# A change to a kernel

A Trainium2 kernel in Tile. Each change is traced through the code before it is run; then its result is given, and at the end why.

## The inputs

From the reference program:

~~~python
D_MODEL = 1024
BATCH = 1
SEQ = 256
DEPTH = 1
MEM_LEN = 256
CHUNK = 128
SG_GROUPS = 8
SG_GROUP_DIM = 64
SG_WIDTH = SG_GROUPS * SG_GROUP_DIM
MLA_HEADS = 8
MLA_NOPE = 64
MLA_ROPE = 32
MLA_V = 64
MLA_QK = MLA_NOPE + MLA_ROPE
MLA_Q_RANK = 384
MLA_KV_RANK = 256
MLA_WIDTH = MLA_HEADS * MLA_V
MEM_HEADS = 4
MEM_HEAD_DIM = 128
MEM_WIDTH = MEM_HEADS * MEM_HEAD_DIM
N_BRANCH = 3
D_FF = 2816
ROPE_BASE = 10000.0
EPS = 1e-6
Q_BLOCK = 128
NEG = -1e30
COL_U = 0
COL_V = COL_U + SG_WIDTH
COL_CQ = COL_V + SG_WIDTH
COL_CKV = COL_CQ + MLA_Q_RANK
COL_KR = COL_CKV + MLA_KV_RANK
COL_QM = COL_KR + MLA_ROPE
COL_GATE = COL_QM + MEM_WIDTH
IN_COLS = COL_GATE + N_BRANCH * D_MODEL
GRID_W = 64
CTX_LEN = 256
N_MIXERS = 2
CONV_WIDTH = 3
GLA_HEADS = 4
GLA_DK_TOT = D_MODEL // 2
GLA_DV_TOT = D_MODEL
GLA_DK = GLA_DK_TOT // GLA_HEADS
GLA_DV = GLA_DV_TOT // GLA_HEADS
GLA_GATE_RANK = 16
GLA_TAU = 16.0
GLA_CHUNK = 64
D_FF_2 = -(-8 * D_MODEL // (3 * 256)) * 256
N_ADA = 6
def setup_inputs(seed=0):
    out = dict(first_inputs(seed))
    for name, value in second_inputs(seed + 1).items():
        if name != "x":
            out[name + "_2"] = value
    return out
def setup_inputs(seed=0):
    import zlib
    import numpy as np
    out = dict(_drawn_inputs(seed))
    spreads = {}
    factors = {'b_gate': 8.0,
     'sg_ln_g': 28.644,
     'sg_ln_b': 64.0,
     'mla_cq_norm': 8.0,
     'mla_ckv_norm': 8.0,
     'mla_q_norm': 8.0,
     'mla_k_norm': 8.0,
     'mem_norm': 8.0,
     'mem_q_norm': 8.0,
     'mem_k_norm': 8.0,
     'ffn2_norm': 3.046,
     'ada_b_2': 3.959,
     'norm1_g_2': 5.463,
     'norm2_g_2': 64.0,
     'final_g_2': 7.825,
     'sg_b': 5.055}
    for name, (base, spread) in spreads.items():
        noise = np.random.default_rng([zlib.crc32(name.encode()), seed]).standard_normal(out[name].shape)
        drawn = base * np.exp(spread * noise) if base else spread * noise
        out[name] = __import__('jax').numpy.asarray(drawn.astype(out[name].dtype))
    for name, factor in factors.items():
        out[name] = (out[name] * factor).astype(out[name].dtype)
    return out
~~~

## The kernel

This version passes the check below. Parts that the changes do not touch are left out, as marked.

~~~python
from contextlib import ExitStack
import concourse.bass as bass
import concourse.tile as tile
from concourse import mybir
from concourse._compat import with_exitstack
from concourse.masks import make_identity
F32 = mybir.dt.float32
F32R = mybir.dt.float32r
I32 = mybir.dt.int32
AF = mybir.ActivationFunctionType
ALU = mybir.AluOpType
AX = mybir.AxisListType
PSUM = bass.MemoryType.PSUM
T = 256
D = 1024
KD = 8
FF = 2816
KF = 22
EPS = 1e-6
NEG = -1e30
H = 8
QK = 96
MH = 4
ROPE_INV = [
    1.0, 0.56234133, 0.31622776, 0.17782794, 0.1, 0.056234132, 0.031622775, 0.017782794,
    0.01, 0.0056234132, 0.0031622776, 0.0017782794, 0.001, 0.0005623413, 0.00031622776, 0.00017782794,
]
TWO_PI_PARTS = (6.28125, 0.00193023681640625, 5.066394805908203e-06, 3.968374073792802e-09)
_ROUND = 12582912.0
WARM = (9, 9)
class Unit:
    def __init__(self, weights, pe, before=None, uses=()):
        self.weights, self.pe, self.before, self.uses = weights, pe, before, uses
@with_exitstack
def block_kernel(ctx: ExitStack, tc: tile.TileContext, A: dict, out: bass.AP):
    nc = tc.nc
    act = nc.scalar.activation
    tt = nc.vector.tensor_tensor
    stt = nc.vector.scalar_tensor_tensor
    ts = nc.vector.tensor_scalar
    ptt = nc.gpsimd.tensor_tensor
    mm = nc.tensor.matmul
    ADD, SUB, MUL, MAX = ALU.add, ALU.subtract, ALU.mult, ALU.max
    ctx.enter_context(tc.manual_schedule())
    pers = ctx.enter_context(tc.tile_pool(name="pers", bufs=1))
    wp = ctx.enter_context(tc.tile_pool(name="wp", bufs=3))
    sm = ctx.enter_context(tc.tile_pool(name="sm", bufs=2))
    ps = ctx.enter_context(tc.tile_pool(name="ps", bufs=8, space=PSUM))
    def bank(shape):
        return ps.tile(shape, F32, tag="bank", name="bank")
    def small(n, tag, bufs=2):
        return sm.tile([128, n], F32, tag=tag, name=tag, bufs=bufs)
    M = (slice(0, 128), slice(128, 256))
    def wsrc(w, k0, k1, c0, c1):
        return w[128 * k0:128 * k1, c0:c1].rearrange("(k p) f -> p k f", p=128)
    class Weight:
        def __init__(self, src, a, b, gain=None):
            self.src, self.a, self.b, self.gain = src, a, b, gain
        def load(self):
            if self.src is None:
                return
            self.raw = wp.tile([128, self.a, self.b], F32, tag="raw", name="raw")
            nc.sync.dma_start(self.raw, self.src)
        def split(self):
            if self.src is None:
                return
            a = self.a
            self.hi = wp.tile([128, a, self.b], F32R, tag="whi", name="whi")
            self.lo = wp.tile([128, a, self.b], F32R, tag="wlo", name="wlo")
# ... lines 70 to 85 left out
    def mm3(o, sh, sl, mh, ml, start, stop):
        mm(o, sh, mh, start=start, stop=False)
        mm(o, sh, ml, start=False, stop=False)
        mm(o, sl, mh, start=False, stop=stop)
    def kouter(groups, mh, ml, n, ks=None):
        for k in (range(n) if ks is None else ks):
            for p, w, cs in groups:
                mm3(p, w.hi[:, k, cs], w.lo[:, k, cs], mh(k), ml(k), k == 0, k == n - 1)
    def tokmajor(p, sh, sl, w, t, k0, n, cs=slice(None)):
        s = slice(128 * t, 128 * t + 128)
        for k in range(k0, k0 + w.a):
            wh, wl = w.hi[:, k - k0, cs], w.lo[:, k - k0, cs]
            mm(p, sh(k)[:, s], wh, start=(k == 0), stop=False)
            mm(p, sh(k)[:, s], wl, start=False, stop=False)
            mm(p, sl(k)[:, s], wh, start=False, stop=(k == n - 1))
    sides = []
    state = {"split": 0, "load": 0, "real": 0}
    def side(g):
        sides.append(g)
        return g
    def wait(n):
        for _ in range(n):
            yield
    def step_sides():
        for g in list(sides):
            try:
                next(g)
            except StopIteration:
                sides.remove(g)
    def finish(g):
        for _ in g:
            pass
        if g in sides:
            sides.remove(g)
    def loads(n):
        while state["load"] < min(n, len(stream)):
            stream[state["load"]].load()
            state["load"] += 1
    def splits(limit):
        while state["split"] < len(stream):
            w = stream[state["split"]]
            real = isinstance(w, Weight)
            if real and state["real"] >= limit:
                return
            state["split"] += 1
            state["real"] += real
            yield from w.split()
            loads(state["split"] + 3)
    def plan(units):
        real = []
        for n, u in enumerate(units):
            stream.extend(u.weights)
            real.extend(w for w in u.weights if isinstance(w, Weight))
            for w in (*u.weights, *u.uses):
                w.until = n
            u.last = len(real)
        for n, u in enumerate(units):
            u.free = next((i for i, w in enumerate(real) if w.until > n), len(real))
    def run(units):
        for u in units:
# ... lines 146 to 150 left out
            for r in gen:
                if r is not None:
                    post = r
                else:
                    step_sides()
            jobs = [j for j in (splits(u.free + 3), post) if j is not None]
# ... lines 157 to 163 left out
    ident = pers.tile([128, 128], F32, name="ident")
    make_identity(nc, ident)
    ones = pers.tile([128, 128], F32, name="ones")
    nc.vector.memset(ones, 1.0)
    warm = small(1, "warm", 1)
    act(warm, ones[:, 0:1], AF.Silu)
    def rsqrt(dst, ssum, n, scale):
        a, h, t = small(n, "rq_a"), small(n, "rq_h"), small(n, "rq_t")
        i = sm.tile([128, n], I32, tag="rq_i", name="rq_i")
        ts(a, ssum, scale, EPS, op0=MUL, op1=ADD)
        ts(i, a.bitcast(I32), 1, None, op0=ALU.arith_shift_right)
        ts(h, a, -0.5, None, op0=MUL)
        ts(dst.bitcast(I32), i, -1, 0x5F3759DF, op0=MUL, op1=ADD)
        for _ in range(3):
            tt(t, dst, dst, op=MUL)
            tt(t, t, h, op=MUL)
            stt(dst, t, 1.5, dst, op0=ADD, op1=MUL)
    xT = pers.tile([128, KD, T], F32, name="xT")
    NX = T + 2
    X = {}
    def xparts():
        X["h"] = pers.tile([128, KD, NX], F32R, tag="xhi", name="xhi")
        X["l"] = pers.tile([128, KD, NX], F32R, tag="xlo", name="xlo")
    def parts_of(h, l, n=T):
        return (lambda k: h[:, k, 0:n]), (lambda k: l[:, k, 0:n])
    def feed(k, g):
        xk = xT[:, k, :]
        xh, xl = X["h"][:, k, 0:T], X["l"][:, k, 0:T]
        act(xh, xk, AF.Copy, scale=g)
        stt(xl, xk, g, xh.bitcast(F32), op0=MUL, op1=SUB)
        if k == 0:
            X["sq"] = sm.tile([128, T], F32, tag="sqacc", name="sqacc")
            act(X["sq"], xk, AF.Square)
        else:
            sq = sm.tile([128, T], F32, tag="sq", name="sq")
            act(sq, xk, AF.Square)
            ptt(X["sq"], X["sq"], sq, op=ADD)
    def norm_col():
        pc = bank([128, 2])
        for t in range(2):
            mm(pc[:, t:t + 1], X["sq"][:, 128 * t:128 * t + 128], ones[:, 0:1], start=True, stop=True)
        rc = small(2, "rcol")
        rsqrt(rc, pc, 2, 1.0 / D)
        X["rc"] = rc
        X["rw"] = []
        for t in range(2):
            rw = sm.tile([128, 128], F32, tag="rw", name="rw")
            ts(rw, ones, rc[:, t:t + 1], None, op0=MUL)
            X["rw"].append(rw)
    def norm_row(half=False):
        pb = bank([128, T])
        for t in range(2):
            mm(pb[:, 128 * t:128 * t + 128], X["rw"][t], ident, start=True, stop=True)
        X["rb"] = sm.tile([128, T], F32, tag="rb", name="rb", bufs=1)
        act(X["rb"], pb, AF.Copy)
        if half:
            X["rh"] = sm.tile([128, T], F32, tag="rh", name="rh", bufs=1)
            act(X["rh"], pb, AF.Copy, scale=0.5)
    def bc2(ap, n=2):
        return ap.unsqueeze(1).to_broadcast([128, n, T])
    prow = pers.tile([128, 128], F32, name="prow")
    prow2 = pers.tile([40, 128], F32, name="prow2")
    pcol = pers.tile([128, 128], F32, name="pcol")
    pcol2 = pers.tile([128, 40], F32, name="pcol2")
    silc = pers.tile([128, 8], F32, name="silc")
    COL = {}
    at = 0
    VECS = (("mix_norm", 8), ("mem_norm", 8), ("ffn2_norm", 8), ("norm1_g_2", 8), ("norm2_g_2", 8),
# ... lines 232 to 236 left out
    NROW = at
    def load_params():
        for name, n in VECS:
            src = A[name]
            if name == "sg_b":
                src = src[0]
            elif name == "conv_w_2":
                src = src[0].rearrange("t (n p) -> (t n) p", p=128)
            else:
                src = src[0].rearrange("(n p) -> n p", p=128)
            nc.gpsimd.dma_start(prow[COL[name]:COL[name] + n, :], src)
        nc.gpsimd.dma_start(prow2, A["ada_b_2"][0, 0:5120].rearrange("(n p) -> n p", p=128))
    def params():
        pt = bank([128, NROW])
        nc.tensor.transpose(pt, prow[:NROW, :], ident[:NROW, :NROW])
        nc.vector.tensor_copy(pcol[:, 0:NROW], pt)
        pt = bank([128, 40])
        nc.tensor.transpose(pt, prow2, ident[:40, :40])
        nc.vector.tensor_copy(pcol2, pt)
        act(silc, pcol[:, COL["c_2"]:COL["c_2"] + 8], AF.Silu)
    def col(name, i=0):
        return pcol[:, COL[name] + i:COL[name] + i + 1]
    adac = pers.tile([128, 40], F32, name="adac")
    ACC = {}
    class Ada:
        def __init__(self, c, k2):
            self.c, self.k2 = c, k2
        def load(self):
            self.raw = wp.tile([128, 2, 1024], F32, tag="raw", name="araw")
            nc.sync.dma_start(self.raw, wsrc(A["ada_w_2"][0], 2 * self.k2, 2 * self.k2 + 2,
                                             1024 * self.c, 1024 * self.c + 1024))
        def split(self):
            for j in range(2):
                k = 2 * self.k2 + j
                if k == 0:
                    if "done" in ACC:
                        finish(ACC["done"])
                    ACC["a"] = sm.tile([128, 1024], F32, tag="adacc", name="adacc", bufs=1)
                    ts(ACC["a"], self.raw[:, 0, :], silc[:, 0:1], None, op0=MUL)
                else:
                    stt(ACC["a"], self.raw[:, j, :], silc[:, k:k + 1], ACC["a"], op0=MUL, op1=ADD)
                yield
            if self.k2 == 3:
                ACC["done"] = side(self.done())
        def done(self):
            for _ in range(4):
                yield
            acc = ACC["a"]
            if self.c < 5:
                pc = bank([128, 8])
                for j in range(8):
                    mm(pc[:, j:j + 1], acc[:, 128 * j:128 * j + 128], ones[:, 0:1], start=True, stop=True)
                tt(adac[:, 8 * self.c:8 * self.c + 8], pc, pcol2[:, 8 * self.c:8 * self.c + 8], op=ADD)
            else:
                for j in range(2):
                    pb = bank([128, 512])
                    mm(pb, ones, acc[:, 512 * j:512 * j + 512], start=True, stop=True)
                    g2 = ACC["g2b"][:, 512 * j:512 * j + 512]
                    tt(g2, pb, g2, op=ADD)
    g1p = pers.tile([128, 8], F32, name="g1p")
    g2p = pers.tile([128, 8], F32, name="g2p")
    stage = {}
    def open_pool(name, bufs):
        stage[name] = tc.tile_pool(name=name, bufs=bufs)
        return stage[name].__enter__()
    def close_pool(*names):
        for name in names:
            stage.pop(name).__exit__(None, None, None)
    H_ = {}
    def swiglu_post(pg, pu, i, n):
        rr = bc2(X["rb"], n)
        gr = H_["tmp"].tile([128, 2, T], F32, tag="gr", name="gr")[:, 0:n, :]
        tt(gr, pg, rr, op=MUL)
        act(gr, gr, AF.Silu)
        yield
        tt(gr, gr, pu, op=MUL)
        hh, hl = H_["hh"][:, i:i + n, :], H_["hl"][:, i:i + n, :]
        act(hh, gr, AF.Copy)
        yield
        tt(hl, gr, hh.bitcast(F32), op=SUB)
    def open_hid(n):
        def f():
            H_["tmp"] = open_pool("tmp" + n, 2)
            hid = H_["pool"] = open_pool("hid" + n, 1)
            H_["hh"] = hid.tile([128, KF, T], F32R, name="hh")
            H_["hl"] = hid.tile([128, KF, T], F32R, name="hl")
        return f
    def ffn_up_units(w, n, first=None):
        us = []
        banks = {}
        def wt(j):
            return [Weight(wsrc(w, 0, 8, c0 + 256 * j, c0 + 256 * j + 256), 8, 256) for c0 in (0, FF)]
        def pe0(*ws):
            b = [[bank([128, T]) for m in range(2)] for _ in ws]
            banks[0] = b
            kouter([(b[q][m], ws[q], M[m]) for q in range(2) for m in range(2)], *parts_of(X["h"], X["l"]), KD)
            yield
        def post0(pg, pu):
            norm_row(True)
            for m in range(2):
                yield from swiglu_post(banks[0][0][m].unsqueeze(1), banks[0][1][m].unsqueeze(1), m, 1)
            yield from swiglu_post(pg, pu, 2, 2)
        def pe(j, q):
            def f(wt_):
                p = bank([128, 2, T])
                banks[j, q] = p
                for m in range(2):
                    kouter([(p[:, m, :], wt_, M[m])], *parts_of(X["h"], X["l"]), KD)
                    if m == 0:
                        yield
                if j == 1 and q == 0:
                    norm_col()
                elif q == 1:
                    pg = banks.pop((j, 0))
                    yield post0(pg, p) if j == 1 else swiglu_post(pg, p, 2 * j, 2)
            return f
        us.append(first(banks) if first else Unit(wt(0), pe0, before=open_hid(n)))
        for j in range(1, KF // 2):
            for q, wq in enumerate(wt(j)):
                us.append(Unit([wq], pe(j, q)))
        return us
    def ffn_down_units(w, gain, before=None):
        us = []
        banks = {}
        def pe(mp, k0, k1):
            def f(wt_):
                if k0 == 0:
                    banks[mp] = [bank([128, T]) for _ in range(2)]
                hh, hl = H_["hh"], H_["hl"]
                for m in range(2):
                    for k in range(k0, k1):
                        mm3(banks[mp][m], wt_.hi[:, k - k0, M[m]], wt_.lo[:, k - k0, M[m]],
                            hh[:, k, :], hl[:, k, :], k == 0, k == KF - 1)
                    if m == 0:
                        yield
                if k1 == KF:
                    yield post(mp)
            return f
        def post(mp):
            for m in range(2):
                i = 2 * mp + m
                y = H_["tmp"].tile([128, T], F32, tag="y", name="y")
                tt(y, banks[mp][m], X["rh"], op=MUL)
                tt(xT[:, i, :], xT[:, i, :], y, op=ADD)
                feed(i, gain(i))
                yield
        for mp in range(4):
            for k0, k1 in ((0, 8), (8, 16), (16, KF)):
                us.append(Unit([Weight(wsrc(w, k0, k1, 256 * mp, 256 * mp + 256), k1 - k0, 256)], pe(mp, k0, k1),
                               before=before if mp == 0 and k0 == 0 else None))
        return us
    mkT = pers.tile([128, MH, T], F32, name="mkT")
    mv = pers.tile([128, 2, 512], F32, name="mv")
    MEM = {}
    class MemRows:
        def load(self):
            MEM["raw"] = wp.tile([128, 2, D], F32, tag="raw", name="m_tm")
            nc.sync.dma_start(MEM["raw"], A["mem"][0].rearrange("(t p) f -> p t f", p=128))
        def split(self):
            MEM["side"] = side(mem_prep())
            yield
    def mem_prep():
        for _ in range(4):
# ... lines 400 to 402 left out
        mh = mp.tile([128, KD, T], F32R, name="mh")
        ml = mp.tile([128, KD, T], F32R, name="ml")
        MEM["h"], MEM["l"] = mh, ml
        sh = small(4, "msh", 1)
        for q in range(4):
            px = bank([128, 2, T])
            for j in range(2):
                k = 2 * q + j
                for t in range(2):
                    nc.tensor.transpose(px[:, j, 128 * t:128 * t + 128], raw[:, t, 128 * k:128 * k + 128], ident)
            for j in range(2):
                k = 2 * q + j
                act(mh[:, k, :], px[:, j, :], AF.Copy, scale=col("mem_norm", k))
                stt(ml[:, k, :], px[:, j, :], col("mem_norm", k), mh[:, k, :].bitcast(F32), op0=MUL, op1=SUB)
            junk = H_["tmp"].tile([128, 512], F32, tag="gr", name="junk")
            t, c = q // 2, q % 2
            act(junk, raw[:, t, 512 * c:512 * c + 512], AF.Square, accum_out=sh[:, q:q + 1])
            yield
        ss = small(2, "mss")
        s4 = sh.rearrange("p (t c) -> p t c", c=2)
        tt(ss, s4[:, :, 0], s4[:, :, 1], op=ADD)
        MEM["r"] = small(2, "mrm", 1)
        rsqrt(MEM["r"], ss, 2, 1.0 / D)
    def mem_units():
# ... lines 427 to 429 left out
        def pe(c, k0):
            def f(wt_):
                if k0 == 0:
                    if c == 0:
                        finish(MEM["side"])
                    banks[c] = [bank([128, 512]) for _ in range(2)]
                for t in range(2):
                    tokmajor(banks[c][t], lambda k: MEM["h"][:, k, :], lambda k: MEM["l"][:, k, :], wt_, t, k0, KD)
                    if t == 0:
                        yield
                if k0 == 4:
                    yield post(c)
            return f
        def post(c):
# ... lines 444 to 451 left out
            for t in range(2):
                sq = H_["tmp"].tile([128, MH, 128], F32, tag="gr", name="sqk")
# ... lines 454 to 458 left out
            for t in range(2):
                ts(hr[:, 4 * t:4 * t + 4], hr[:, 4 * t:4 * t + 4], rm[:, t:t + 1], None, op0=MUL)
                z = H_["tmp"].tile([128, MH, 128], F32, tag="gr", name="kn")
# ... lines 462 to 466 left out
        def kT_side(kn):
            for _ in range(4):
                yield
            for t in range(2):
                px = bank([128, MH, 128])
                for h in range(MH):
                    nc.tensor.transpose(px[:, h, :], kn[t][:, h, :], ident)
                act(mkT[:, :, 128 * t:128 * t + 128], px, AF.Copy, scale=col("mem_k_norm"))
# ... lines 475 to 478 left out
    MC = {}
    def mix_consts():
        yield
        pos_i = pers.tile([128, 2], I32, name="pos_i")
        nc.gpsimd.dma_start(pos_i, A["positions"].rearrange("o (t p) -> p (o t)", p=128))
        inv = pers.tile([128, 16], F32, name="inv")
        for j in range(16):
            nc.gpsimd.memset(inv[:, j:j + 1], ROPE_INV[j])
        for n, key in (("mla_q_norm", "qg"), ("mla_k_norm", "kg")):
            MC[key] = pers.tile([128, QK], F32, name=key)
            nc.gpsimd.dma_start(MC[key], A[n][0:1, :].to_broadcast([128, QK]))
        mask = MC["mask"] = pers.tile([128, T], F32, name="mask")
        nc.gpsimd.memset(mask, 0.0)
        nc.gpsimd.affine_select(mask[:, 128:T], mask[:, 128:T], pattern=[[-1, 128]], compare_op=ALU.is_ge,
                                fill=NEG, base=0, channel_multiplier=1)
        yield
        yield
        posf = small(2, "posf", 1)
        nc.vector.tensor_copy(posf, pos_i)
        ang = small(32, "ang", 1).rearrange("p (t j) -> p t j", j=16)
        for t in range(2):
            ts(ang[:, t, :], inv, posf[:, t:t + 1], None, op0=MUL)
        turns = small(32, "turns", 1).rearrange("p (t j) -> p t j", j=16)
        ts(turns, ang, 0.15915494309189535, _ROUND, op0=MUL, op1=ADD)
        ts(turns, turns, -_ROUND, None, op0=ADD)
        for part in TWO_PI_PARTS:
            stt(ang, turns, -part, ang, op0=MUL, op1=ADD)
        ts(ang, ang, 3.1415925, -3.1415925, op0=ALU.min, op1=MAX)
        yield
        sin = MC["sin"] = pers.tile([128, 2, 16], F32, name="sin")
        cos = MC["cos"] = pers.tile([128, 2, 16], F32, name="cos")
        act(sin, ang, AF.Sin)
        act(cos, ang, AF.Sin, scale=0.5)
        tt(cos, cos, cos, op=MUL)
        ts(cos, cos, -2.0, 1.0, op0=MUL, op1=ADD)
    def mix_units():
        us = []
        win = A["w_in"][0]
        B = {}
        G = {}
        def w3(shape, dt=F32, name="w3"):
            return B["mx"].tile(shape, dt, tag="w3", name=name, bufs=8)
        def w2(shape, name="w2"):
            return B["mx"].tile(shape, F32, tag="w2", name=name, bufs=6)
        def y4(shape, dt=F32R, name="y4"):
            return B["mx"].tile(shape, dt, tag="y4", name=name, bufs=4)
        def begin():
            B["mx"] = open_pool("mx", 1)
# ... lines 527 to 542 left out
        def lr_post():
# ... lines 544 to 546 left out
            kr = B["kr"] = B["mx"].tile([128, 2, 32], F32, name="kr")
# ... lines 548 to 565 left out
        def lr_T():
            yield from wait(4)
            z = B["lrz"]
            for q, (key, n) in enumerate((("cq", 3), ("ck", 2))):
# ... lines 570 to 579 left out
        def headchain(zs, g, key, after=()):
            hs, hr = small(16, "hs16"), small(16, "hr16")
            for t in range(2):
                sq = w3([128, H, QK], name="sq")
                ptt(sq, zs[t], zs[t], op=MUL)
                yield from wait(2)
                nc.vector.tensor_reduce(hs[:, 8 * t:8 * t + 8], sq, axis=AX.X, op=ADD)
            yield
            rsqrt(hr, hs, 16, 1.0 / QK)
            dst = B[key] = B["mx"].tile([QK, H, T], F32, name=key)
# ... lines 590 to 595 left out
            for t in range(2):
# ... lines 597 to 606 left out
                tt(x2, r[:, 2], r[:, 3], op=ADD)
                yield from wait(3)
                for hp in range(2):
                    px = bank([QK, 4, 128])
# ... lines 611 to 614 left out
        def uq_pe(w0, w1):
            ws = (w0, w1)
            B["uq"] = {}
            for t in range(2):
                for c in range(2):
                    p = B["uq"][t, c] = bank([128, 4, QK])
                    tokmajor(p.rearrange("p h d -> p (h d)"), lambda k: B["cqh"][:, k, :], lambda k: B["cql"][:, k, :],
                             ws[c], t, 0, 3)
                yield
            yield uq_post()
        def uq_post():
            zs = []
            for t in range(2):
                z = w3([128, H, QK], name="qz")
                for c in range(2):
                    act(z[:, 4 * c:4 * c + 4, :], B["uq"][t, c], AF.Copy)
                zs.append(z)
                yield
            B["qside"] = side(headchain(zs, MC["qg"], "qT"))
        def ukv_pe(w):
            B["ukv"] = {}
            for t in range(2):
                for c in range(2):
                    p = B["ukv"][t, c] = bank([128, 4, 128])
                    tokmajor(p.rearrange("p h d -> p (h d)"), lambda k: B["ckh"][:, k, :], lambda k: B["ckl"][:, k, :],
                             w, t, 0, 2, slice(512 * c, 512 * c + 512))
                yield
            yield ukv_post()
        def ukv_post():
            zs = []
            vb = B["vb"] = B["mx"].tile([128, 2, H, 64], F32, name="vb")
# ... lines 646 to 672 left out
        def mq_T(zs):
            yield from wait(4)
            mqT = B["mqT"] = B["mx"].tile([128, MH, T], F32, name="mqT")
            for t in range(2):
                px = bank([128, MH, 128])
                for h in range(MH):
                    nc.tensor.transpose(px[:, h, :], zs[t][:, h, :], ident)
                act(mqT[:, :, 128 * t:128 * t + 128], px, AF.Copy, scale=col("mem_q_norm"))
                yield
        def to_parts(y, yh, yl, t):
            px = bank([128, 4, 128])
            for j in range(4):
                nc.tensor.transpose(px[:, j, :], y[:, 128 * j:128 * j + 128], ident)
            s = slice(128 * t, 128 * t + 128)
            act(yh[:, :, s], px, AF.Copy)
            tt(yl[:, :, s], px, yh[:, :, s].bitcast(F32), op=SUB)
        def v_post():
            uv = B["uv"] = B["mx"].tile([128, 4, 512], F32, tag="m8", name="uv")
            for t in range(2):
                act(uv[:, 2 + t, :], B["v"][t], AF.Gelu, scale=X["rc"][:, t:t + 1])
                yield
            B["sg"] = side(sg_side())
        def u_post():
            for t in range(2):
                act(B["uv"][:, t, :], B["u"][t], AF.Gelu, scale=X["rc"][:, t:t + 1])
                yield
            B["udone"] = True
        def sg_side():
# ... lines 701 to 724 left out
            for t in range(2):
# ... lines 726 to 728 left out
                ptt(vt, vt, lnw[1], op=ADD)
            yield from wait(4)
            for q in range(2):
                px = bank([128, 4, 128])
# ... lines 733 to 749 left out
            for t in range(2):
                ptt(mts[t], mts[t], uv[:, t, :], op=MUL)
            yield from wait(3)
            for t in range(2):
                to_parts(mts[t], yh, yl, t)
                yield
        def gate_unit(b, mp, sig=()):
            def f(wt_):
                p = bank([128, 2, T])
                for m in range(2):
                    kouter([(p[:, m, :], wt_, M[m])], *parts_of(X["h"], X["l"]), KD)
                    if m == 0:
                        yield
                yield post(p)
            def post(p):
                g = G[b, mp] = w3([128, 2, T], name="gate")
                tt(g, p, bc2(X["rb"]), op=MUL)
                yield
                for bb in sig:
                    yield from sigmoids(bb)
            c0 = 2208 + 1024 * b + 256 * mp
            us.append(Unit([Weight(wsrc(win, 0, 8, c0, c0 + 256), 8, 256)], f))
        def sigmoids(b):
            for mp in range(4):
                for m in range(2):
                    act(G[b, mp][:, m, :], G[b, mp][:, m, :], AF.Sigmoid, bias=col("b_gate", 8 * b + 2 * mp + m))
                yield
        def branch_units(b, wname, ykey, need, post2=None, before=None):
            def pe(hf):
                def f(wt_):
                    yh, yl = B[ykey]
                    if hf == 0 and b == 0:
                        B["merged"] = B["mx"].tile([128, KD, T], F32, tag="m8", name="merged")
# ... lines 783 to 822 left out
        def softmax2(e):
            ef = e.rearrange("p h k -> p (h k)")
            px = bank([128, 4, 128])
            for j in range(4):
                nc.tensor.transpose(px[:, j, :], ef[:, 128 * j:128 * j + 128], ident)
            eT = w2([128, 4, 128], "eT")
            act(eT, px, AF.Copy)
            return eT
        def attention(lag=2):
# ... lines 832 to 837 left out
            E, ET, S, O = {}, {}, {}, {}
# ... lines 839 to 887 left out
        def start_attention():
            finish(B["mqside"])
            B["att"] = side(attention())
# ... lines 891 to 913 left out
        def pre_c():
            finish(B["att"])
# ... lines 916 to 918 left out
        def before_c():
            old()
            for b in (2, 1):
                for _ in sigmoids(b):
                    pass
        us[nb].before = before_c
        def merged_parts(mp):
            ks = slice(2 * mp, 2 * mp + 2)
            md = B["merged"][:, ks, :]
            h, l = w3([128, 2, T], F32R, "mh"), w3([128, 2, T], F32R, "ml")
            act(h, md, AF.Copy)
            tt(l, md, h.bitcast(F32), op=SUB)
            O_[mp] = (h, l)
        O_ = {}
# ... lines 933 to 948 left out
        def wo_post(mp, b):
            for m in range(len(b)):
                i = 2 * mp + m
                tt(xT[:, i, :], xT[:, i, :], b[m], op=ADD)
                feed(i, col("ffn2_norm", i))
                yield
# ... lines 955 to 958 left out
    def shift_cols(s0):
        xh, xl = X["h"], X["l"]
        for p in (xh, xl):
            nc.vector.memset(p[:, :, T:NX].bitcast(F32), 0.0)
        sh = adac[:, s0:s0 + 8].unsqueeze(2)
        nc.vector.tensor_copy(xh[:, :, T:T + 1], sh)
        tt(xl[:, :, T:T + 1], sh, xh[:, :, T:T + 1].bitcast(F32), op=SUB)
    def conv_units():
        us = []
        B = {}
# ... lines 969 to 972 left out
            def f(*wts):
                for a, b_ in zip(ws, wts):
                    pass
                if q == 0:
                    loc[i] = [bank([128, NX]) for _ in range(3)]
                p = loc[i]
                hl = parts_of(X["h"], X["l"], NX)
                cs = M[i % 2]
                kouter([(p[q], ws[q], cs)], *hl, KD)
                if q == 2:
                    yield post(i)
            return f
        def first(*ws):
            loc[0] = [bank([128, NX]) for _ in range(3)]
            kouter([(loc[0][q], ws[q], M[0]) for q in range(3)], *parts_of(X["h"], X["l"], NX), KD)
            norm_col()
            yield
        def begin():
            B["tmp"] = open_pool("cvt", 2)
            cv = open_pool("cv", 1)
            B["yh"] = cv.tile([128, KD, T], F32R, name="cyh")
            B["yl"] = cv.tile([128, KD, T], F32R, name="cyl")
        def post(i):
# ... lines 996 to 998 left out
            bb = tmp.tile([128, 3], F32, tag="bb", name="bb")
            for q in range(3):
                act(bb[:, q:q + 1], p[q][:, T:T + 1], AF.Copy)
            t1 = tmp.tile([128, T], F32, tag="t1", name="t1")
            t2 = tmp.tile([128, T], F32, tag="t2", name="t2")
            t3 = tmp.tile([128, T], F32, tag="t3", name="t3")
            cvv = tmp.tile([128, 4, 64], F32, tag="cvv", name="cvv")
# ... lines 1006 to 1023 left out
        def post0():
            norm_row()
            yield from post(0)
# ... lines 1027 to 1037 left out
                        def pe_first(*a, pe1=pe1):
                            for r in pe1(*a):
                                yield r
                            yield post0()
                        u.pe = pe_first
                    us.append(u)
        def out_first(*ws):
            xparts()
            shift_cols(24)
            b = [bank([128, T]) for _ in range(4)]
            kouter([(b[m], ws[m // 2], M[m % 2]) for m in range(4)], *parts_of(B["yh"], B["yl"]), KD)
            yield out_post(b, 0)
        def out_pe(mp):
            def f(wt_):
                b = [bank([128, T]) for _ in range(2)]
                for m in range(2):
                    kouter([(b[m], wt_, M[m])], *parts_of(B["yh"], B["yl"]), KD)
                    if m == 0:
                        yield
                yield out_post(b, 2 * mp)
            return f
        def out_post(b, i0):
            for m, p in enumerate(b):
                i = i0 + m
                stt(xT[:, i, :], p, adac[:, 16 + i:17 + i], xT[:, i, :], op0=MUL, op1=ADD)
                feed(i, g2p[:, i:i + 1])
                yield
# ... lines 1065 to 1070 left out
    def last_units():
# ... lines 1072 to 1074 left out
        def begin():
            F3["tmp"] = open_pool("tmp3", 2)
            hid = open_pool("hid3", 1)
            for n, sh, dt in (("hh", [128, KF, T], F32R), ("hl", [128, KF, T], F32R), ("x4", [128, 2, D], F32),
                              ("fgb", [128, D], F32), ("g2b", [128, D], F32), ("part", [128, 2], F32),
                              ("root", [128, 2], F32)):
                F3[n] = hid.tile(sh, dt, name="f3" + n)
            ACC["g2b"] = F3["g2b"]
            nc.gpsimd.dma_start(F3["fgb"], A["final_g_2"].unsqueeze(0).to_broadcast([128, D]))
            nc.gpsimd.dma_start(F3["g2b"], A["ada_b_2"][0:1, 5120:6144].to_broadcast([128, D]))
        def post(i):
            pg, pu = loc.pop(i)
            tmp, rb = F3["tmp"], X["rb"]
            bb = tmp.tile([128, 2], F32, tag="bb", name="bb")
            act(bb[:, 0:1], pg[:, T:T + 1], AF.Copy)
            act(bb[:, 1:2], pu[:, T:T + 1], AF.Copy)
            gr = tmp.tile([128, T], F32, tag="gr", name="gr")
            ur = tmp.tile([128, T], F32, tag="ur", name="ur")
# ... lines 1093 to 1101 left out
        def first(*ws):
            b = [[bank([128, NX]) for _ in range(2)] for m in range(2)]
            loc[0], loc[1] = b
            kouter([(b[m][q], ws[q], M[m]) for m in range(2) for q in range(2)], *parts_of(X["h"], X["l"], NX), KD)
            norm_col()
            yield
        def tile_unit(i, q, wq):
            def f(*_):
                if q == 0:
                    loc[i] = [bank([128, NX]) for _ in range(2)]
                kouter([(loc[i][q], wq, M[i % 2])], *parts_of(X["h"], X["l"], NX), KD)
                if i == 2 and q == 1:
                    yield post0()
                elif q == 1:
                    yield post(i)
            return f
        def post0():
            norm_row()
            yield from post(0)
            yield from post(1)
            yield from post(2)
        for j in range(KF // 2):
            ws = [Weight(wsrc(w, 0, 8, c0 + 256 * j, c0 + 256 * j + 256), 8, 256) for c0 in (0, FF)]
# ... lines 1125 to 1127 left out
            for m in range(2):
                for q in range(2):
                    us.append(Unit([ws[q]] if m == 0 else [], tile_unit(2 * j + m, q, ws[q]), uses=[ws[q]]))
        def x4_side():
            for q in range(4):
                yield
                t, hf = q // 2, q % 2
                px = bank([128, 4, 128])
                for n in range(4):
                    nc.tensor.transpose(px[:, n, :], xT[:, 4 * hf + n, 128 * t:128 * t + 128], ident)
                act(F3["x4"][:, t, 512 * hf:512 * hf + 512], px.rearrange("p a b -> p (a b)"), AF.Copy)
                yield
        us[12].before = lambda: side(x4_side())
        wd = A["ffn_w_out_2"][0]
        pd = {}
        CH = ((0, 512), (512, 768), (768, 1024))
        ss = small(6, "fss", 1).rearrange("p (t c) -> p t c", c=3)
        def down(ci, k0, k1):
            def f(wt_):
                c0, c1 = CH[ci]
                if k0 == 0:
                    pd[ci] = [bank([128, c1 - c0]) for _ in range(2)]
                for t in range(2):
                    tokmajor(pd[ci][t], lambda k: F3["hh"][:, k, :], lambda k: F3["hl"][:, k, :], wt_, t, k0, KF)
                    if t == 0:
                        yield
                if k1 == KF:
                    yield dpost(ci)
            return f
        def down_last(t, ws):
            def f(*_):
                c0, c1 = CH[-1]
                if ws[0][0] == 0:
                    pd[t, 2] = bank([128, c1 - c0])
                for k0, w in ws:
                    tokmajor(pd[t, 2], lambda k: F3["hh"][:, k, :], lambda k: F3["hl"][:, k, :], w, t, k0, KF)
                    yield
                if ws[-1][0] + ws[-1][1].a == KF:
                    yield finale(t)
            return f
        def dpost_t(p, t, ci):
            c0, c1 = CH[ci]
            xs = F3["x4"][:, t, c0:c1]
            y = F3["tmp"].tile([128, 512], F32, tag="yf", name="yf")[:, 0:c1 - c0]
            tt(y, p, F3["g2b"][:, c0:c1], op=MUL)
            tt(xs, xs, y, op=ADD)
            act(y, xs, AF.Square, accum_out=ss[:, t, ci:ci + 1])
            tt(xs, xs, F3["fgb"][:, c0:c1], op=MUL)
        def dpost(ci):
            for t in range(2):
                dpost_t(pd[ci][t], t, ci)
                yield
            if ci == 1:
                tt(F3["part"], ss[:, :, 0], ss[:, :, 1], op=ADD)
                ts(F3["part"], F3["part"], 1.0 / D, EPS, op0=MUL, op1=ADD)
                act(F3["root"], F3["part"], AF.Sqrt)
        def finale(t):
            part, root = F3["part"][:, t:t + 1], F3["root"][:, t:t + 1]
            dpost_t(pd[t, 2], t, 2)
            s = ss[:, t, 2:3]
            act(root, s, AF.Sqrt, scale=1.0 / D, bias=part)
            v, y = small(1, "fv"), small(1, "fy")
            ts(v, s, 1.0 / D, part, op0=MUL, op1=ADD)
            nc.vector.reciprocal(y, root)
            stt(v, y, v, y, op0=MUL, op1=MUL)
            ts(v, v, -0.5, 1.5, op0=MUL, op1=ADD)
            tt(y, y, v, op=MUL)
            for c0, c1, q in ((0, 320, nc.scalar), (320, 672, nc.sync), (672, 1024, nc.sync)):
                xs = F3["x4"][:, t, c0:c1]
                if q is nc.scalar:
                    act(xs, xs, AF.Copy, scale=y)
                else:
                    ts(xs, xs, y, None, op0=MUL)
                q.dma_start(out[0, 128 * t:128 * t + 128, c0:c1], xs)
            yield
        for ci, (c0, c1) in enumerate(CH):
            st = 4 if c1 - c0 == 512 else 8
            ws = [(k0, Weight(wsrc(wd, k0, min(k0 + st, KF), c0, c1), min(st, KF - k0), c1 - c0))
                  for k0 in range(0, KF, st)]
# ... lines 1207 to 1212 left out
    frow = pers.tile([8, 128], F32, name="frow")
    fcol = pers.tile([128, 8], F32, name="fcol")
    def first_unit(banks):
        w = A["ffn1_w_gu"][0]
        ws = [Weight(None, 8, 256) for _ in range(2)]
        def before():
            open_hid("1")()
            xin = open_pool("xin", 1)
            x_tm = xin.tile([128, 2, D], F32, name="x_tm")
            xparts()
            for wt_ in ws:
                wt_.raw = wp.tile([128, 8, 256], F32, tag="raw", name="raw")
                wt_.hi = wp.tile([128, 8, 256], F32R, tag="whi", name="whi")
                wt_.lo = wp.tile([128, 8, 256], F32R, tag="wlo", name="wlo")
            first = [(x_tm[:, :, 0:256], A["x"][0, :, 0:256].rearrange("(t p) f -> p t f", p=128)),
                     (frow, A["ffn1_norm"][0].rearrange("(n p) -> n p", p=128))]
            for q in range(4):
                if q > 0:
                    cs = slice(256 * q, 256 * q + 256)
                    first.append((x_tm[:, :, cs], A["x"][0, :, cs].rearrange("(t p) f -> p t f", p=128)))
                for wt_, c0 in zip(ws, (0, FF)):
                    first.append((wt_.raw[:, 2 * q:2 * q + 2, :], wsrc(w, 2 * q, 2 * q + 2, c0, c0 + 256)))
            for n, (dst, src) in enumerate(first):
                (nc.sync, nc.scalar)[n % 2].dma_start(dst, src)
            loads(3)
            wu = xin.tile([128, T], F32R, name="wu")
            nc.vector.memset(wu.bitcast(F32), 0.0)
            pw = bank([128, T])
            def keep_warm(n):
                for _ in range(n):
                    mm(pw, wu[:, 0:128], wu, start=True, stop=True)
            keep_warm(WARM[0])
            pt = bank([128, 8])
            nc.tensor.transpose(pt, frow, ident[:8, :8])
            nc.vector.tensor_copy(fcol, pt)
            px = {}
            def tr(q):
                for j in range(2):
                    k = 2 * q + j
                    px[k] = bank([128, T])
                    for t in range(2):
                        nc.tensor.transpose(px[k][:, 128 * t:128 * t + 128], x_tm[:, t, 128 * k:128 * k + 128], ident)
            tr(0)
            keep_warm(WARM[1])
            b = [[bank([128, T]) for m in range(2)] for _ in ws]
            banks[0] = b
            def part(q, i):
                ks = slice(2 * q, 2 * q + 2)
                act(ws[i].hi[:, ks, :], ws[i].raw[:, ks, :], AF.Copy)
                tt(ws[i].lo[:, ks, :], ws[i].raw[:, ks, :], ws[i].hi[:, ks, :].bitcast(F32), op=SUB)
            def xpart(q):
                for j in range(2):
                    k = 2 * q + j
                    xh = X["h"][:, k, 0:T]
                    act(xh, px[k], AF.Copy, scale=fcol[:, k:k + 1])
                    stt(X["l"][:, k, 0:T], px[k], fcol[:, k:k + 1], xh.bitcast(F32), op0=MUL, op1=SUB)
            def squares(q):
                for k in (2 * q, 2 * q + 1):
                    act(xT[:, k, :], px[k], AF.Copy)
                    if k == 0:
                        sq = X["sq"] = sm.tile([128, T], F32, tag="sqacc", name="sqacc")
                    else:
                        sq = sm.tile([128, T], F32, tag="sq", name="sq")
                    ptt(sq, xT[:, k, :], xT[:, k, :], op=MUL)
                    if k > 0:
                        ptt(X["sq"], X["sq"], sq, op=ADD)
            for q in range(4):
                part(q, 0)
                xpart(q)
                for i in range(2):
                    if i == 1:
                        part(q, 1)
                        squares(q)
                        if q < 3:
                            tr(q + 1)
                    kouter([(b[i][m], ws[i], M[m]) for m in range(2)], *parts_of(X["h"], X["l"]), KD,
                           (2 * q, 2 * q + 1))
            close_pool("xin")
            load_params()
        def pe(*_):
            yield
        return Unit(ws, pe, before=before)
    up1 = ffn_up_units(A["ffn1_w_gu"][0], "1", first_unit)
    mem = mem_units()
    dn1 = ffn_down_units(A["ffn1_w_down"][0], lambda i: col("mix_norm", i), before=xparts)
    mix = mix_units()
    up2 = ffn_up_units(A["ffn2_w_gu"][0], "2")
    dn2 = ffn_down_units(A["ffn2_w_down"][0], lambda i: g1p[:, i:i + 1])
    cnv = conv_units()
    fin = last_units()
    up1[7].before = lambda: (params(), side(mix_consts()))
    up1[-6].weights.append(MemRows())
    slots = [up1[n] for n in (12, 14, 16, 18, 20)] + [mem[1]] + dn1[0::2]
    slots += up2[2:18:2]
    for n, u in enumerate(slots):
        u.weights.append(Ada(n // 4, n % 4))
    for k2 in range(4):
        fin[4 * k2 + 8].weights.append(Ada(5, k2))
    def dn2_begin():
        xparts()
        stt(g1p, adac[:, 8:16], 1.0, pcol[:, COL["norm1_g_2"]:COL["norm1_g_2"] + 8], op0=ADD, op1=MUL)
        shift_cols(0)
    dn2[0].before = dn2_begin
    mix_begin = mix[0].before
    mix[0].before = lambda: (close_pool("hid1", "tmp1"), mix_begin())
    up2_begin = up2[0].before
    def to_up2():
        close_pool("mx")
        up2_begin()
    up2[0].before = to_up2
    cnv_begin = cnv[0].before
    cnv[0].before = lambda: (close_pool("hid2", "tmp2"), cnv_begin())
    cout = cnv[-3].pe
    def g2p_first(*ws):
        stt(g2p, adac[:, 32:40], 1.0, pcol[:, COL["norm2_g_2"]:COL["norm2_g_2"] + 8], op0=ADD, op1=MUL)
        yield from cout(*ws)
    cnv[-3].pe = g2p_first
    fin_begin = fin[0].before
    fin[0].before = lambda: (close_pool("cv", "cvt"), fin_begin())
    units = up1 + mem + dn1 + mix + up2 + dn2 + cnv + fin
    plan(units)
    run(units)
    close_pool("hid3", "tmp3")
_INS = [
    "x", "mem", "positions", "ffn1_norm", "ffn1_w_gu", "ffn1_w_down", "mix_norm", "w_in", "b_gate",
    "sg_ln_g", "sg_ln_b", "sg_w", "sg_b", "mla_cq_norm", "mla_w_uq", "mla_ckv_norm", "mla_w_ukv",
    "mla_q_norm", "mla_k_norm", "mem_norm", "mem_w_kv", "mem_q_norm", "mem_k_norm", "w_branch_a",
# ... lines 1340 to 1343 left out
def kernel(**inputs):
    import numpy as _np
    import concourse.bacc as _bacc
    import concourse.tile as _tile
    from concourse import mybir as _mybir
    from concourse.bass_utils import run_bass_kernel_spmd as _run
    nc = _bacc.Bacc("TRN2", target_bir_lowering=False, num_devices=1)
    arrays, aps = {}, {}
    for name in _INS:
        a = _np.ascontiguousarray(inputs[name])
        arrays["in_" + name] = a
        aps[name] = nc.dram_tensor("in_" + name, a.shape, _mybir.dt.from_np(a.dtype), kind="ExternalInput").ap()
    out = nc.dram_tensor("out_0", (1, T, D), F32, kind="ExternalOutput").ap()
# ... lines 1357 to 1361 left out
~~~

## The check

Each version is built for the chip and then run in the instruction-level simulator with its race detector on. The run must end, and the outputs must be finite and agree with the reference within bounds. A version can fail by a data race, a semaphore race, a deadlock, NaN or inf, wrong values, a read of memory that it has not written, or a refusal by the build. The simulator fills memory that was never written with NaN and refuses most reads of bytes that still belong to an earlier tile. Tile gives a tile its slot at its first write; tiles of one tag take their slots in the order in which the code first writes them, while other ready work may be reordered; a deadlock over slots is found when the kernel is built. The race detector takes semaphore waits and drains, with what follows from them, as order. Queue order serves between TensorE's matmuls and transposes, except in the row-tile case below; on another engine it does not order a compute instruction's write after an earlier compute instruction's read, whatever the distance. It also counts as data races, when nothing orders them, two engines on one PSUM bank and 32-partition quadrant, reads included; two matmuls from different row tiles of one tiling mode into one bank and quadrant; and two Pool instructions in which different Q7 cores both read or both write the same 16 partitions, the cores being counted from each operand's start partition. A wait on an engine's compute instruction covers its earlier compute instructions. Most reads of SBUF or PSUM bytes last written under another tensor's name are refused, padding included.

## Change 1, to the kernel above

~~~diff
--- before.py
+++ after.py
@@ -27,7 +27,7 @@
 ]
 TWO_PI_PARTS = (6.28125, 0.00193023681640625, 5.066394805908203e-06, 3.968374073792802e-09)
 _ROUND = 12582912.0
-WARM = (9, 9)
+WARM = (9, 8)
 class Unit:
     def __init__(self, weights, pe, before=None, uses=()):
         self.weights, self.pe, self.before, self.uses = weights, pe, before, uses
@@ -277,16 +277,18 @@
                     stt(ACC["a"], self.raw[:, j, :], silc[:, k:k + 1], ACC["a"], op0=MUL, op1=ADD)
                 yield
             if self.k2 == 3:
-                ACC["done"] = side(self.done())
-        def done(self):
-            for _ in range(4):
-                yield
-            acc = ACC["a"]
+                ACC["done"] = side(self.done(ACC["a"]))
+        def done(self, acc):
+            yield from wait(8)
             if self.c < 5:
-                pc = bank([128, 8])
-                for j in range(8):
-                    mm(pc[:, j:j + 1], acc[:, 128 * j:128 * j + 128], ones[:, 0:1], start=True, stop=True)
-                tt(adac[:, 8 * self.c:8 * self.c + 8], pc, pcol2[:, 8 * self.c:8 * self.c + 8], op=ADD)
+                part = small(8, "adp")
+                for q in range(2):
+                    px = bank([128, 4, 128])
+                    for j in range(4):
+                        nc.tensor.transpose(px[:, j, :], acc[:, 512 * q + 128 * j:512 * q + 128 * j + 128], ident)
+                    nc.vector.tensor_reduce(part[:, 4 * q:4 * q + 4], px, axis=AX.X, op=ADD)
+                    yield
+                tt(adac[:, 8 * self.c:8 * self.c + 8], part, pcol2[:, 8 * self.c:8 * self.c + 8], op=ADD)
             else:
                 for j in range(2):
                     pb = bank([128, 512])
@@ -1233,7 +1235,7 @@
                 for wt_, c0 in zip(ws, (0, FF)):
                     first.append((wt_.raw[:, 2 * q:2 * q + 2, :], wsrc(w, 2 * q, 2 * q + 2, c0, c0 + 256)))
             for n, (dst, src) in enumerate(first):
-                (nc.sync, nc.scalar)[n % 2].dma_start(dst, src)
+                (nc.scalar if n == 1 else nc.sync).dma_start(dst, src)
             loads(3)
             wu = xin.tile([128, T], F32R, name="wu")
             nc.vector.memset(wu.bitcast(F32), 0.0)
@@ -1279,12 +1281,12 @@
             for q in range(4):
                 part(q, 0)
                 xpart(q)
+                if q < 3:
+                    tr(q + 1)
                 for i in range(2):
                     if i == 1:
                         part(q, 1)
                         squares(q)
-                        if q < 3:
-                            tr(q + 1)
                     kouter([(b[i][m], ws[i], M[m]) for m in range(2)], *parts_of(X["h"], X["l"]), KD,
                            (2 * q, 2 * q + 1))
             close_pool("xin")
@@ -1300,10 +1302,10 @@
     dn2 = ffn_down_units(A["ffn2_w_down"][0], lambda i: g1p[:, i:i + 1])
     cnv = conv_units()
     fin = last_units()
-    up1[7].before = lambda: (params(), side(mix_consts()))
+    up1[5].before = lambda: (params(), side(mix_consts()))
     up1[-6].weights.append(MemRows())
-    slots = [up1[n] for n in (12, 14, 16, 18, 20)] + [mem[1]] + dn1[0::2]
-    slots += up2[2:18:2]
+    slots = [up1[n] for n in (9, 11, 13, 15, 20)] + [mem[1], mem[3], dn1[1]] + dn1[5::2]
+    slots += up2[2:9:2] + up2[13:20:2]
     for n, u in enumerate(slots):
         u.weights.append(Ada(n // 4, n % 4))
     for k2 in range(4):
~~~

### Trace

**Step 1. Hunks in order.**
- `WARM` becomes `(9, 8)`: one fewer warm-up matmul into `pw`.
- `Ada.done` takes `acc` as an argument and waits 8 steps. For c < 5 it makes eight fp32 transposes into two `bank` tiles, two `tensor_reduce` into `part` (new tag `adp`, [128, 8], two buffers), and one add into `adac`.
- First loads: only n = 1 (`frow`) stays on the scalar queue; the rest go on sync.
- `tr(q + 1)` moves in front of both `kouter` calls of trip q, so it now precedes `squares(q)`.
- `params()` and `mix_consts` move from `up1[7]` to `up1[5]`.
- `slots` is re-laid over up1, mem, dn1 and up2.

**Step 2. Warm-up.** `keep_warm(8)` still writes all of `pw` with start and stop set, and nothing reads `pw`. Closed.

**Step 3. Does the new reduction give the old numbers?** The old matmul gave `pc[f, j]` = sum over p of `acc[p, 128*j + f]`. Now `px[f, j, p] = acc[p, 512*q + 128*j + f]`, reduced over X into `part[f, 4*q + j]`. For q = 0 the source columns are 0..511; for q = 1, j = 3 they are 896..1023 and the destination is column 7. All eight columns are written before the add reads them, so the values agree.

**Step 4. Are its operands legal?** `px` is 4*128*4 = 2048 bytes, exactly one bank. Its four transposes are separate writes with nothing to accumulate; the Trainium skill's PSUM page calls four such transposes in a bank fine, since `first_mm` clears bits and not data. The reduce is VectorE with one PSUM input and an SBUF output. The final add now has `part` and `pcol2` in SBUF, both starting at partition 0, so the VectorE page's different-quadrant hang does not apply. `adp` adds 32 bytes per buffer before padding.

**Step 5. Can `acc` be overwritten while `done` waits?** `adacc` has one buffer. The next accumulator is first written at k = 0, after `finish(ACC["done"])` emits the remaining transposes and reduces. With `acc` bound at creation, the later `ACC["a"]` cannot redirect it. Closed.

**Step 6. PSUM slots in the first unit.** First writes now run `pw`, `pt`, px0, px1, px2, px3, b00, b01: eight. b10 and b11 need two more; `pw` ended with `keep_warm`, and `pt` with the copy to `fcol`, both emitted earlier. In trip 1, `tr(2)` needs two slots. px0 and px1 had their last reads in `squares(0)`, already emitted on ACT. Live tiles are then px2 to px5 plus four b: eight. In trip 2, `tr(3)` takes what `squares(1)` released; trip 3 allocates none. Would a strict rotation hit b00 next, in unit 1? In the passing order the ninth to thirteenth first writes are b10, b11, px4, px5, px6, and px6 would already have met live b00 under strict rotation. So slots come from whatever is free, and px4 to px7 are free then.

**Step 7. Does the earlier `tr` make a cycle?** PE now waits for x quarter q+1 before trip q's matmuls. That DMA stands on sync behind only x and weight loads into fresh tiles, and `loads(3)` comes after them. No DMA there waits for the delayed matmuls. `x_tm` is last read by `tr(3)`, before `close_pool("xin")`. Queue choice affects time only; Tile's waits carry completion.

**Step 8. Is `silc` written before the first Ada?** Unit 0 has two real weights, so at up1 unit n `u.free` is n + 2 and the limit n + 5: the split reaches `up1[n + 3]` and its trailing Ada. `Ada(0, 0)` on `up1[9]` is reached during unit 6. `params()` stands in unit 5's `before`, and `load_params()` in unit 0's. During unit 5 the split stops at the real weight of `up1[9]`. Closed, with one unit of margin.

**Step 9. Slot count and consumers.** 5 + 3 + 4 + 4 + 4 = 20, exactly c = 0..4. c = 0 and 1 finish around up1 and dn1, ahead of `dn2_begin`. c = 2 is complete at `dn1[11]`, c = 3 at `up2[8]`, c = 4 at `up2[19]`; their readers are `out_post`, `shift_cols(24)` and `g2p_first`, all in the convolution. `mem[3]` is consistent with c in two halves and k0 of 0 and 4, though the builder of that list is left out.

**Step 10. Raw ring around `MemRows`.** Raw has three slots. After `MemRows` (position m) is split, load m+3 is queued and takes whatever raw slot is free. Before: m+1 was `up1[16]`'s weight, m+2 an Ada, m+3 `up1[17]`'s weight. Now m+1 is `Ada(0, 3)`, m+2 `up1[16]`'s weight, and m+3 still `up1[17]`'s weight. The same one weight and two Ada yields lie between, so `mem_prep` gets the same number of side steps. The new Ada reads its own raw slot, so it does not block `mem_prep`.

**Step 11. Do eight waits delay c = 5 past its reader?** `done` needs nine steps, and `dpost(0)` reads `g2b`. The loop that drives `jobs` is left out. If sides moved only on PE yields, the six units of the first down group would give only six steps. But sides likely also step in the left-out loop, and about twenty units follow `fin[20]`. This closes only if they do.

**Step 12. Bank pressure of `done`.** Each `px` is read by its reduce before the yield, so one extra bank at a time is held. c = 1 falls among mem and dn1 pairs, c = 3 after up2's four first banks have been drained; the printed holders leave room.

**Step 13. Weighing.** No fault was found. The riskiest new access is `tr(q + 1)` taking two banks before `squares(q)`; the reads in `squares(q - 1)` release exactly two. The remaining doubt is the unseen job loop. A pass is forecast.

Verdict before the run: it passes the check (chance of passing: 87 in 100).

### Result

The version passed the check.

## Why change 1 passed

A near version read memory that it had not written, or went out of bounds:

~~~text
RuntimeError: Attempt to read data for sbuf tensor silc_83 (id: 14) accessed memory that's uninitialized
~~~

From that version to this one:

~~~diff
--- before.py
+++ after.py
@@ -1303,5 +1303,5 @@
     cnv = conv_units()
     fin = last_units()
-    up1[7].before = lambda: (params(), side(mix_consts()))
+    up1[5].before = lambda: (params(), side(mix_consts()))
     up1[-6].weights.append(MemRows())
     slots = [up1[n] for n in (9, 11, 13, 15, 20)] + [mem[1], mem[3], dn1[1]] + dn1[5::2]
~~~

The likeliest place to break is the first read of `silc`, in `Ada.split`: `ts(ACC["a"], self.raw[:, 0, :], silc[:, 0:1], None, op0=MUL)`. `silc` is written only by `params()`.

Splitting runs ahead of the units. Unit 0 of `up1` has two real weights and each later unit one, so at unit n `u.free` is n + 2, and `splits(u.free + 3)` reaches the weight of `up1[n + 3]` plus any `Ada` behind it.

The new slots put `Ada(0, 0)` on `up1[9]`, which is therefore split during unit 6. `up1[5].before` emits `params()` earlier. During unit 5 the limit is 10, and splitting stops at the real weight of `up1[9]`.

The near version differs only in `up1[7].before`, one unit after that read, and its message names `silc_83` as uninitialized. Tile orders a read after a write already issued; it cannot supply a write that the code issues later. In the kernel before the change the first slot was `up1[12]`, split during unit 9, so `up1[7]` was early enough.

The rule is program order, taken from the code and confirmed by the message. The exact unit rests on `run`, partly left out, but the two runs agree with it.

On a chip. No chip run of this version is shown, and a pass in the simulator leaves that open.

The trace in hindsight. Step 8 decided it: it placed the read in unit 6 and the write in unit 5, and its one unit of margin matches the near version's failure when `params()` stands on `up1[7]`. The recount of steps 6, 9 and 10 agrees: eight bank first writes before `b10`, 20 slots for c = 0 to 4, and `up1[17]`'s weight third behind `MemRows` in both versions. Step 11 rested on the left-out job loop; step 12 leaned on holders not all printed, and step 9 on the left-out `mem_units`. The pass settles those three doubts for the simulator.

To carry over. When look-ahead work is moved to earlier units, compute from the look-ahead limit the unit in which its first instruction is emitted, and check that every constant it reads is written by code emitted before that unit.
